# A change to a kernel

A Trainium2 kernel in raw Bass. Each change is traced through the code before it is run; then its result is given, and at the end why.

## The inputs

From the reference program:

~~~python
D_MODEL = 1024
BATCH = 1
SEQ = 512
DEPTH = 2
HEAD_DIM = 64
SB_HEADS = D_MODEL // HEAD_DIM
SW_Q_HEADS = D_MODEL // HEAD_DIM
SW_KV_HEADS = max(1, SW_Q_HEADS // 8)
SW_GROUP = SW_Q_HEADS // SW_KV_HEADS
SW_IN = (SW_Q_HEADS + 2 * SW_KV_HEADS) * HEAD_DIM
WINDOW = 128
BLOCK = 128
ROPE_THETA = 500000.0
ROT_DIM = HEAD_DIM // 4
D_FF = ((8 * D_MODEL // 3 + 255) // 256) * 256
N_MIXERS = 2
N_SB_LAYERS = (DEPTH + 1) // 2
N_SW_LAYERS = DEPTH // 2
EPS = 1e-6
GRID_W = 64
CTX_LEN = 256
A_HEADS = D_MODEL // (2 * HEAD_DIM)
A_WIDTH = A_HEADS * 2 * HEAD_DIM
A_IN_WIDTH = 4 * A_WIDTH
B_HEADS = D_MODEL // HEAD_DIM
B_KV_HEADS = 4
B_GROUP = B_HEADS // B_KV_HEADS
B_WIDTH = B_HEADS * HEAD_DIM
B_KV_WIDTH = B_KV_HEADS * HEAD_DIM
B_IN_WIDTH = 2 * B_WIDTH + 2 * B_KV_WIDTH
MIX_WIDTH = A_WIDTH
Q_BLOCK = 128
BAND = Q_BLOCK + 2 * WINDOW
ROPE_THETA_2 = 10000.0
NORM_EPS = 1e-6
SUBLN_EPS = 1e-5
NEG_INF = -1e30
ATTN_SCALE = HEAD_DIM ** -0.5
N_B_LAYERS = DEPTH // 2
def setup_inputs(seed=0):
    out = dict(first_inputs(seed))
    for name, value in second_inputs(seed + 1).items():
        if name != "x":
            out[name + "_2"] = value
    return out
def setup_inputs(seed=0):
    import zlib
    import numpy as np
    out = dict(_drawn_inputs(seed))
    spreads = {}
    factors = {'sw_q_gain': 8.0,
     'sw_k_gain': 8.0,
     'sw_sinks': 8.0,
     'b_mod_2': 5.761,
     'norm_g_2': 6.971,
     'a_lambda_q1_2': 7.677,
     'a_lambda_k1_2': 8.0,
     'a_subln_g_2': 8.0,
     'b_sink_2': 8.0,
     'final_g_2': 2.732}
    for name, (base, spread) in spreads.items():
        noise = np.random.default_rng([zlib.crc32(name.encode()), seed]).standard_normal(out[name].shape)
        drawn = base * np.exp(spread * noise) if base else spread * noise
        out[name] = __import__('jax').numpy.asarray(drawn.astype(out[name].dtype))
    for name, factor in factors.items():
        out[name] = (out[name] * factor).astype(out[name].dtype)
    return out
~~~

## The kernel

This version passes the check below. Parts that the changes do not touch are left out, as marked.

~~~python
from collections import namedtuple
from contextlib import ExitStack
import numpy as np
import concourse.bass as bass
from concourse import mybir
ALU = mybir.AluOpType
ACT = mybir.ActivationFunctionType
AX_X = mybir.AxisListType.X
F32 = mybir.dt.float32
F32R = mybir.dt.float32r
I32 = mybir.dt.int32
P = 128
D_MODEL = 1024
KT = D_MODEL // P
SEQ = 512
NBLK = SEQ // P
CTX = 256
KEYS = CTX + SEQ
HEAD = 64
# ... lines 20 to 23 left out
SCALE = HEAD ** -0.5
SLOTS = 4
RAWS = 2
START = 1
# ... lines 28 to 35 left out
F_IDENT, F_ROT_SW, F_ROT_AX, F_HEADMEAN, F_MEAN1024, F_MEAN128, F_DUP0, F_DUP1 = range(8)
R_IDENT, R_UPPER, R_ONES, R_SW_PREV, R_CAUSAL, R_B_PREV = range(6)
N_F, N_R = 8, 6
def record(**fields):
    return namedtuple("record", fields)(**fields)
def shape_constants():
    r = np.arange(P)
    row, col = r[:, None], r[None, :]
# ... lines 44 to 68 left out
    rot = (500000.0 ** (-np.arange(0, 16, 2, dtype=np.float64) / 16)).astype(np.float32)
# ... lines 70 to 95 left out
        st = Stage(kind, self.slot0, list(self.uses), **kw)
# ... lines 97 to 99 left out
        st.loop_slot0, st.loop_uses = self.slot0, list(self.uses)
# ... lines 101 to 103 left out
        st.before = dict(self.numbers)
        st.n = {name: self.numbers[name] for name in count}
        for name in count:
            self.numbers[name] += 1
        st.end_slot0, st.end_uses = self.slot0, list(self.uses)
        self.stages.append(st)
def half(st, t, it=0):
    slot = (st.slot0 + t) % SLOTS
    return slot, st.uses[slot] + t // SLOTS + it
def loop_half(st, t, it):
    slot = (st.loop_slot0 + t) % SLOTS
    return slot, st.loop_uses[slot] + it
# ... lines 116 to 134 left out
    norm(48, mod=True, layer=0)
    norm(48, mod=True, layer=0, who="c")
    plan.stage("diff", fixed=4, times=8)
    plan.stage("out", lead=8, w="o0", gated=True, layer=0, ctx=True, count=("res", "cres"))
    norm(56, mod=True, layer=1)
    norm(56, mod=True, layer=1, who="c")
    plan.stage("band", lead=4, fixed=2, times=8)
    plan.stage("out", lead=8, w="o1", gated=True, layer=1, count=("res",))
    norm(64, who="final")
    plan.stage("end")
    return plan
def build_program(nc, a, y_out, debug_after=None, debug_out=None):
    plan = make_plan()
    stages = plan.stages if debug_after is None else plan.stages[:debug_after]
    for st, following in zip(plan.stages, plan.stages[1:] + [None]):
        st.next_kind = following.kind if following else None
# ... lines 151 to 161 left out
             "o0": tiled(a["w_o_2"][0]), "o1": tiled(a["w_o_2"][1])}
    with ExitStack() as ctx:
        def sb(name, shape, dt=F32):
            return ctx.enter_context(nc.sbuf_tensor(name, shape, dt))
        def sem(name):
            return ctx.enter_context(nc.semaphore(name))
        x = sb("x", [P, KT, SEQ])
        xc = sb("xc", [P, KT, CTX])
        act_h, act_l = sb("act_h", [P, KT, SEQ], F32R), sb("act_l", [P, KT, SEQ], F32R)
        raw = sb("raw", [P, RAWS, 1024])
        wh, wl = sb("wh", [P, SLOTS, 1024], F32R), sb("wl", [P, SLOTS, 1024], F32R)
        tmp = sb("tmp", [P, 6, SEQ])
        ssq_c = sb("ssq_c", [P, CTX])
# ... lines 175 to 184 left out
        nlam = sb("nlam", [P, 4])
# ... lines 186 to 188 left out
        st_nm, st_den = sb("st_nm", [P, 2, 4]), sb("st_den", [P, 2, 4])
        def scoped(*tensors):
            with ExitStack() as local:
                return [local.enter_context(nc.sbuf_tensor(n, s, d)) for n, s, d in tensors]
# ... lines 193 to 206 left out
        def windowed(tag, ctx_len, kvs, width):
            keys = ctx_len + SEQ
            names = ["o_h", "o_l", "kdup", "kd_h", "kd_l", "vtok", "vz_h", "vz_l", "q_h", "q_l", "pr",
                     "pt_h", "pt_l", "gs"]
            got = scoped(*[(f"{tag}_{n}", s, d) for n, s, d in (
# ... lines 212 to 214 left out
                ("vz_h", [P, keys // P, 192], F32R), ("vz_l", [P, keys // P, 192], F32R),
                ("q_h", [P, SEQ], F32R), ("q_l", [P, SEQ], F32R),
                ("pr", [P, 2, width], F32),
                ("pt_h", [P, 2, width], F32R), ("pt_l", [P, 2, width], F32R),
                ("gs", [P, 2, SEQ], F32))])
            return record(**dict(zip(names, got)), keys=keys, ctx_len=ctx_len, kvs=kvs)
# ... lines 221 to 234 stand in the diff
        def fconst(i):
            return kf[:, i * P:(i + 1) * P]
        def f32(ap):
            return ap.bitcast(F32)
        def v_of_pair(t):
            return t[:, :, :].rearrange("p b (e n) -> p b e n", n=HEAD)[:, :, 0:4:3, :]
# ... lines 241 to 243 left out
        def by(engine, names, prefix=""):
            got = [sem(prefix + name) for name in names.split()]
            counted[engine] += got
            return got[0] if len(got) == 1 else got
        def family(prefix, **names):
            return {name: by(engine, name, prefix + "_")
                    for engine, listed in names.items() for name in listed.split()}
# ... lines 251 to 259 left out
        xf_done, xlo_done = by("dve", "xf_done xlo_done")
# ... lines 261 to 266 left out
        setup_in, small, tables = sem("setup_in"), sem("small"), sem("tables")
# ... lines 268 to 274 left out
        shared = family("w", pool="zero", pe="dup vtr rot hm sc tr pvd",
                        act="kdc kdh vf vzh qh oh es kc gs qf sqf lnq rr pe pth",
                        dve="kdl vtok vzl ql ol den og t2 rc rp qn mx nm pn ptl rc0")
        totals = {0: "kc gs og", 1: "vf vtr vtok", 2: "zero dup kdc", 4: "kdh kdl",
                  KT: "vzh vzl qh ql oh ol", KT + 1: "qf rot t2 rc rp sqf hm lnq rr qn",
                  2 * KT * NBLK: "sc mx nm pn rc0 den es pe tr pth ptl pvd"}
        totals = {name: total for total, names in totals.items() for name in names.split()}
# ... lines 282 to 288 stand in the diff
            sp.wait_ge(lo_done[slot], START + own)
            if partner is not None:
                sp.wait_ge(lo_done[partner[0]], START + partner[1])
            if not isinstance(n, int) and isinstance(partner[1], int):
                sp.wait_ge(lo_done[slot], START + n)
            dst = raw[:, slot % RAWS, :]
            if len(src.shape) == 3:
                dst = dst.rearrange("p (k n) -> p k n", k=src.shape[1])
            sp.dma_start(dst, src).then_inc(landed[slot], 16)
        def split_hi(act, slot, n):
            act.wait_ge(landed[slot], 16 * n + 16)
            act.wait_ge(product[slot], START + n)
            act.activation(wh[:, slot, :], raw[:, slot % RAWS, :], ACT.Copy).then_inc(hi_done[slot], 1)
        def split_lo(dve, slot, n):
            dve.wait_ge(hi_done[slot], START + n + 1)
            dve.tensor_tensor(wl[:, slot, :], raw[:, slot % RAWS, :], f32(wh[:, slot, :]),
                              ALU.subtract).then_inc(lo_done[slot], 1)
        def three_pass(pe, bank, w_lo, w_hi, r_lo, r_hi, start, stop, skip=False):
            pe.matmul(bank, w_lo, r_hi, start=start, stop=False, skip_group_check=skip)
            pe.matmul(bank, w_hi, r_lo, start=False, stop=False, skip_group_check=skip)
            return pe.matmul(bank, w_hi, r_hi, start=False, stop=stop, skip_group_check=skip)
        def project(pe, slot, n, bank, rh, rl, norm=None, ctx_args=None, ks=range(KT)):
            if 0 in ks:
                pe.wait_ge(lo_done[slot], START + n + 1)
            for k in ks:
                if norm is not None:
                    pe.wait_ge(xlo_done, START + 8 * norm + k + 1)
                last = three_pass(pe, bank, wtile(wl, slot, k), wtile(wh, slot, k), rl[:, k, :],
                                  rh[:, k, :], k == 0, k == KT - 1)
            if ctx_args is not None:
                cbank, ch, cl = ctx_args
                for k in ks:
                    last = three_pass(pe, cbank, wtile(wl, slot, k), wtile(wh, slot, k), cl[:, k, :],
# ... lines 322 to 324 left out
        def square(act, st, n, who="x"):
# ... lines 326 to 333 left out
        def add_square(pool, st, n, who="x"):
            sq, acc, w = (sq_done, acc_done, SEQ) if who == "x" else (csq_done, cacc_done, CTX)
            dst = tmp[:, 4, :] if who == "x" else ssq_c[:, :]
# ... lines 337 to 346 left out
        def ring_partner(st, t, it=0):
# ... lines 348 to 432 left out
        def _(pool):
# ... lines 434 to 453 left out
            for st in stages:
# ... lines 455 to 471 left out
                if st.kind == "sw":
                    pool.dma_start(tmp[:, 4, :].bitcast(I32), a["positions"].to_broadcast([P, SEQ])).then_inc(tables, 16)
                if st.kind in ("diff", "band"):
                    if st.kind == "diff":
                        pool.wait_ge(xlo_done, START + 8 * st.before["norm"])
                    pool.dma_start(tmp[:, 4:6, :], a["axial_table"]).then_inc(tables, 16)
# ... lines 478 to 482 left out
        def pieces(tiles):
            got = []
            for n, (tile, _) in enumerate(tiles):
                if got and n % 4 and got[-1][1] + got[-1][2] == tile:
                    got[-1][2] += 1
# ... lines 488 to 493 stand in the diff
        def run_chunks(engine, chunk):
            with engine.Fori(0, 3) as i:
                for u in range(2):
# ... lines 497 to 500 left out
        def _(pe):
            start(pe, "pe")
            def transposes(bank, src, n):
                for b in range(n):
                    last = pe.transpose(psf[:, bank * SEQ + b * P:bank * SEQ + (b + 1) * P],
                                        src(b), fconst(F_IDENT))
                return last
# ... lines 508 to 518 left out
            def modulation(st):
                pe.wait_ge(sc_done, 1)
                pe.wait_ge(consts_done, 3)
                for l in range(2):
                    with pe.Fori(0, 6) as i:
                        for t in range(4):
# ... lines 525 to 527 left out
                            bank = psf[:, bass.ds(i * 8 + 48 * l + 2 * t, 2)]
                            for k in range(KT):
                                last = three_pass(pe, bank, wtile(wl, slot, k), wtile(wh, slot, k),
                                                  sc_l[:, k, :], sc_h[:, k, :], k == 0, k == KT - 1)
                            last.then_inc(product[slot], 1)
            def norm(st):
# ... lines 534 to 582 left out
                def scores(i, e):
                    pe.wait_ge(B.ql, START + i + 1)
                    pe.wait_ge(B.kl, START + i + 1)
                    pe.wait_ge(B.zout, START + i * 2 + e)
                    pe.wait_ge(B.sub0, START + i * 2 + e)
                    r = slice(HEAD * e, HEAD * e + HEAD)
                    for j in range(NBLK):
                        last = three_pass(pe, psf[:, zoff[j]:zoff[j] + SEQ - j * P],
                                          sbk_l[r, j * P:(j + 1) * P], sbk_h[r, j * P:(j + 1) * P],
                                          sbq_l[r, j * P:], sbq_h[r, j * P:], True, True)
                    last.then_inc(B.z, 1)
# ... lines 594 to 647 left out
            def rope_rotate(w, job, rot, rot_bank, normed):
                if normed:
                    pe.wait_ge(w.qn, job + 1 + w.base.qn)
                else:
                    pe.wait_ge(w.qf, job + 1 + w.base.qf)
                pe.matmul(ps[:, rot_bank, :], fconst(rot), tmp[:, 0, :], start=True,
                          stop=True).then_inc(w.rot, 1)
            def rope(w, job, rot, ms_bank, rot_bank, normed):
                if normed:
                    rope_mean(w, job, ms_bank)
                rope_rotate(w, job, rot, rot_bank, normed)
            def window(st, w, cfg, tiles_of, normed):
# ... lines 660 to 712 left out
                def transposed(c, k):
                    pe.wait_ge(w.pn, c * STEPS + k + 1 + w.base.pn)
                    pe.wait_ge(w.ptl, c * STEPS + k + w.base.ptl)
                    transposes(4, lambda b: cfg.pr[:, k % 2, b * P:(b + 1) * P],
                               len(tiles_of(k // 2))).then_inc(w.tr, 1)
                def values(c, k):
                    j, e = divmod(k, 2)
                    tiles = tiles_of(j)
                    pe.wait_ge(w.ptl, c * STEPS + k + 1 + w.base.ptl)
                    if k == 0:
                        pe.wait_ge(w.vzl, c + 1 + w.base.vzl)
                        pe.wait_ge(w.ol, c + w.base.ol)
                    for b, (tile, _) in enumerate(tiles):
                        v = slice(HEAD * (1 - e), HEAD * (1 - e) + P)
                        last = three_pass(pe, ps[:, 7, j * P:(j + 1) * P], cfg.vz_l[:, tile, v],
                                          cfg.vz_h[:, tile, v], cfg.pt_l[:, e, b * P:(b + 1) * P],
                                          cfg.pt_h[:, e, b * P:(b + 1) * P],
                                          e == 0 and b == 0, e == 1 and b == len(tiles) - 1)
                    last.then_inc(w.pvd, 1)
# ... lines 732 to 765 left out
                rope(w, cfg.kvs // 2, rot, 5, 6, normed)
                if has_ctx:
                    gate(0)
# ... lines 769 to 830 stand in the diff
                        pe.wait_ge(xup_done, START + i * 4 + (8 * r + t - 3))
                        if st.ctx:
                            pe.wait_ge(cup_done, START + i * 4 + (8 * st.n["cres"] + t - 3))
                        project(pe, *half(st, t, i), ps[:, t, :], oh, ol,
                                ctx_args=(ps[:, 4 + t, 0:CTX], actc_h, actc_l) if st.ctx else None)
            def end():
                pe.wait_ge(xf_done, START + 8 * stages[-1].before["norm"])
# ... lines 838 to 857 left out
                    window(st, W["bw"], bw, band_tiles, False)
# ... lines 859 to 863 left out
        def _(act):
# ... lines 865 to 1014 left out
            def rope(w, job, bank, normed, slot, n, used=None):
                act.wait_ge(product[slot], START + n + 1)
                act.wait_ge(w.rp, job + w.base.rp)
                if used is not None:
                    act.wait_ge(*used)
                act.activation(tmp[:, 0, :], ps[:, bank, :], ACT.Copy).then_inc(w.qf, 1)
                if normed:
                    act.activation(tmp[:, 1, :], ps[:, bank, :], ACT.Square).then_inc(w.sqf, 1)
# ... lines 1023 to 1027 left out
            def window(st, w, cfg, tiles_of, normed):
# ... lines 1029 to 1067 left out
                def exponentials(c, k):
                    n, e, W = c * STEPS + k, k % 2, len(tiles_of(k // 2)) * P
                    act.wait_ge(w.nm, n + 1 + w.base.nm)
                    act.wait_ge(w.tr, c * STEPS + max(k - 1, 0) + w.base.tr)
                    act.activation(cfg.pr[:, e, 0:W], psf[:, 1024 * e:1024 * e + W], ACT.Exp,
                                   bias=st_nm[:, 0, e:e + 1], scale=SCALE,
                                   accum_out=st_den[:, 0, e:e + 1]).then_inc(w.pe, 1)
                    act.activation(st_den[:, 1, e:e + 1], sinks[:, which, bass.ds(c * 2 + e, 1)], ACT.Exp,
                                   bias=st_nm[:, 0, e:e + 1]).then_inc(w.es, 1)
# ... lines 1077 to 1088 left out
                def chunk(i, u, more_queries):
# ... lines 1090 to 1120 left out
                    if has_ctx:
                        act.wait_ge(w.og, 1 + w.base.og)
                        act.wait_ge(w.og, c + 1 + w.base.og)
                        act.activation(cfg.o_h[:, c, :], tmp[:, 1, :], ACT.Copy).then_inc(w.oh, 1)
                    else:
                        act.wait_ge(w.pvd, 1 + w.base.pvd)
                        act.wait_ge(w.pvd, c * STEPS + STEPS + w.base.pvd)
                        act.activation(cfg.o_h[:, c, :], ps[:, 7, :], ACT.Copy).then_inc(w.oh, 1)
# ... lines 1129 to 1132 left out
                if has_ctx:
                    split_hi(act, *loop_half(st, 0, 1))
                    gate(0, 0)
# ... lines 1136 to 1181 stand in the diff
                    act.activation(tmp[:, 0, :], ps[:, 0, :], ACT.Ln, bias=eps_t[:, 1:2]).then_inc(w.oln, 1)
                    act.activation(tmp[:, 1, 0:CTX], ps[:, 1, 0:CTX], ACT.Ln, bias=eps_t[:, 1:2]).then_inc(w.oln, 1)
# ... lines 1184 to 1194 stand in the diff
                    if n < 6 or more(st):
                        split_hi(act, *half(st, n + 2))
                    square(act, st, n)
# ... lines 1198 to 1201 left out
            def end():
                for b in range(NBLK):
                    act.wait_ge(etr_done, 2 * b + 1)
                    act.activation(yrows[:, b, 0:SEQ], ps[:, 2 * b, :], ACT.Copy).then_inc(rows_out, 1)
# ... lines 1206 to 1222 left out
                    window(st, W["bw"], bw, band_tiles, False)
# ... lines 1224 to 1228 left out
        def _(dve):
# ... lines 1230 to 1235 left out
            def setup():
# ... lines 1237 to 1239 left out
                for col, value in enumerate((EPS, SUBLN_EPS, float(np.pi / 2), 1.0)):
                    last = dve.memset(eps_t[:, col:col + 1], value)
# ... lines 1242 to 1356 left out
            def stick_breaking(st):
# ... lines 1358 to 1374 left out
                def diagonals(t, which, op, before, g, done):
                    dve.wait_ge(before, START + g + 1)
                    for j, col in enumerate((0, 512, 1024, 896)):
                        last = dve.tensor_tensor(t[:, col:col + P], t[:, col:col + P], diag[:, which, :], op)
# ... lines 1379 to 1396 left out
                def pair(i, nxt):
# ... lines 1398 to 1416 left out
                    dve.tensor_tensor(o_l[:, i, :], ps[:, 5, :], f32(o_h[:, i, :]), ALU.subtract).then_inc(B.ol, 1)
# ... lines 1418 to 1424 left out
                with dve.Fori(0, 7) as i:
                    pair(i, True)
                pair(7, False)
            def rope_scale(w, job, gain):
# ... lines 1429 to 1435 stand in the diff
                dve.tensor_tensor(tmp[:, 3, :], ps[:, rot_bank, :], tmp[:, 5, :], ALU.mult).then_inc(w.t2, 1)
# ... lines 1437 to 1443 stand in the diff
                link(dve.tensor_copy(t5, t4.bitcast(I32)))
                link(dve.tensor_scalar(t5, t5, inv_freq[:, 0:1], None, ALU.mult))
                link(dve.tensor_scalar(t0, t5, float(1 / (2 * np.pi)), ROUND, ALU.mult, ALU.add))
                link(dve.tensor_scalar(t0, t0, ROUND, None, ALU.subtract))
# ... lines 1448 to 1451 left out
            def window(st, w, cfg, tiles_of, normed):
# ... lines 1453 to 1455 left out
                dve.wait_ge(xlo_done, START + 8 * st.before["norm"])
# ... lines 1457 to 1475 left out
                def maximum(c, k):
                    n, e, W = c * STEPS + k, k % 2, len(tiles_of(k // 2)) * P
                    dve.wait_ge(w.sc, n + 1 + w.base.sc)
                    dve.tensor_reduce(st_den[:, 1, 2 + e:3 + e], psf[:, 1024 * e:1024 * e + W],
                                      AX_X, ALU.max, negate=True).then_inc(w.mx, 1)
# ... lines 1481 to 1509 left out
                def chunk(i, u, more_queries):
# ... lines 1511 to 1550 left out
                    dve.wait_ge(w.pvd, c * STEPS + STEPS + w.base.pvd)
                    if has_ctx:
                        dve.tensor_tensor(tmp[:, 1, :], ps[:, 7, :], cfg.gs[:, u, :], ALU.mult).then_inc(w.og, 1)
                        dve.wait_ge(w.oh, c + 1 + w.base.oh)
                        dve.tensor_tensor(cfg.o_l[:, c, :], tmp[:, 1, :], f32(cfg.o_h[:, c, :]),
                                          ALU.subtract).then_inc(w.ol, 1)
                    else:
                        dve.wait_ge(w.oh, c + 1 + w.base.oh)
                        dve.tensor_tensor(cfg.o_l[:, c, :], ps[:, 7, :], f32(cfg.o_h[:, c, :]),
                                          ALU.subtract).then_inc(w.ol, 1)
                dve.wait_ge(w.zero, 2 + w.base.zero)
                if normed:
                    rope_scale(w, cfg.kvs // 2, vec[:, 89:90])
                query(0)
                if has_ctx:
                    split_lo(dve, *loop_half(st, 0, 1))
# ... lines 1567 to 1639 stand in the diff
                for n in range(KT):
                    if n < 6 or more(st):
                        split_lo(dve, *half(st, n + 2))
                    residual(st, n, n % 4, mod[:, st.layer, 16 + n, 0:1] if st.gated else 1.0, *half(st, n))
# ... lines 1644 to 1665 left out
                    window(st, W["bw"], bw, band_tiles, False)
# ... lines 1667 to 1687 left out
~~~

## The check

Each version is built for the chip and then run in the instruction-level simulator with its race detector on. The run must end, and the outputs must be finite and agree with the reference within bounds. A version can fail by a data race, a semaphore race, a deadlock, NaN or inf, wrong values, a read of memory that it has not written, or a refusal by the build. The simulator fills memory that was never written with NaN and refuses most reads of bytes that still belong to an earlier tile.

## Change 1, to the kernel above

~~~diff
--- before.py
+++ after.py
@@ -221,14 +221,14 @@
         sw = windowed("sw", 0, 2, 256)
         bw = windowed("bw", CTX, 4, 640)
         actc_h, actc_l = scoped(("actc_h", [P, KT, CTX], F32R), ("actc_l", [P, KT, CTX], F32R))
-        (_, _, ao_h, ao_l, oc, aq_h, aq_l, ak_h, ak_l, av_h, av_l, apr, apt_h, apt_l) = scoped(
+        (_, _, ao, oc, aq, ak, av, ag, aq_h, aq_l, ak_h, ak_l, av_h, av_l, apr, apt_h, apt_l) = scoped(
             ("a_pad_h", [P, KT, CTX], F32R), ("a_pad_l", [P, KT, CTX], F32R),
-            ("ao_h", [P, KT, SEQ], F32R), ("ao_l", [P, KT, SEQ], F32R), ("oc", [P, KT, CTX], F32),
+            ("ao", [P, KT, SEQ], F32), ("oc", [P, KT, CTX], F32),
+            ("aq", [P, KEYS], F32), ("ak", [P, KEYS], F32), ("av", [P, KEYS], F32), ("ag", [P, KEYS], F32),
             ("aq_h", [P, KEYS], F32R), ("aq_l", [P, KEYS], F32R),
             ("ak_h", [P, KEYS], F32R), ("ak_l", [P, KEYS], F32R),
-            ("av_h", [P, KEYS // P, P], F32R), ("av_l", [P, KEYS // P, P], F32R),
-            ("apr", [P, 2, KEYS], F32),
-            ("apt_h", [P, KEYS // P, P], F32R), ("apt_l", [P, KEYS // P, P], F32R))
+            ("av_h", [P, KEYS], F32R), ("av_l", [P, KEYS], F32R),
+            ("apr", [P, 2, KEYS], F32), ("apt_h", [P, KEYS], F32R), ("apt_l", [P, KEYS], F32R))
         (yt, yrows) = scoped(("yt", [P, KT, SEQ], F32), ("yrows", [P, NBLK, D_MODEL], F32))
         ps = ctx.enter_context(nc.psum_tensor("ps", [P, 8, SEQ], F32))
         psf = ps[:, :, :].rearrange("p b f -> p (b f)")
@@ -282,7 +282,7 @@
         zeros = record(**dict.fromkeys(totals, START))
         W = {"sw": record(**shared, base=zeros),
              "bw": record(**shared, base=record(**{name: START + totals[name] for name in totals}))}
-        A = record(**family("a", pe="vtr oms rot sc tr pvd",
+        A = record(**family("a", pe="first vtr oms rot sc tr pvd",
                    act="qh kh vf vh gsc osq osqc or_ orc fh oln qf pe pth",
                    dve="ql kl vl rc1 pn0 on onc og ogc fl t2 rc rp mx nm pn ptl rc0"), base=zeros)
         def load(sp, src, slot, n, partner, own=0):
@@ -488,6 +488,10 @@
                 else:
                     got.append([n * P, tile, 1])
             return got
+        DIFF_BANKS = ((ps[:, 3, :], ps[:, 4, 0:CTX]), (ps[:, 5, :], ps[:, 6, CTX:]),
+                      (ps[:, 3, :], ps[:, 4, 0:CTX]), (ps[:, 5, :], ps[:, 6, CTX:]))
+        DIFF_STEPS = 6
+        DIFF_GAPS = ((2, 2), (2, 2), (4, 2), (4, 2), (4, 2), (4, 2))
         STEPS = 2 * NBLK
         def next_chunk(i, u):
             return (i * 2 + 1, i, 1) if u == 0 else (i * 2 + 2, i + 1, 0)
@@ -769,62 +773,90 @@
                 run_chunks(pe, chunk)
             def differential(st):
                 w = A
-                pe.wait_ge(xlo_done, START + 8 * st.before["norm"])
-                with pe.Fori(0, 8) as h:
-                    pe.wait_ge(w.fl, START + h)
-                    for t in range(4):
-                        project(pe, *loop_half(st, t, h), ps[:, t, :], act_h, act_l,
-                                ctx_args=(ps[:, 4 + t, 0:CTX], actc_h, actc_l))
-                    rope(w, h * 2, F_ROT_AX, None, 0, False)
-                    rope(w, h * 2 + 1, F_ROT_AX, None, 1, False)
+                def unit(h, t, ks):
+                    if 0 in ks:
+                        pe.wait_ge(*((w.vf, START + h), (w.gsc, START + h), (w.rp, START + 2 * h + 1),
+                                     (w.rp, START + 2 * h + 2))[t])
+                    bank, ctx_bank = DIFF_BANKS[t]
+                    project(pe, *loop_half(st, t, h), bank, act_h, act_l,
+                            ctx_args=(ctx_bank, actc_h, actc_l), ks=ks)
+                def rotate(h, t):
+                    rope_rotate(w, 2 * h + t, F_ROT_AX, (3, 5)[t], False)
+                def scores(h, j):
+                    if j == 0:
+                        pe.wait_ge(w.ql, START + h + 1)
+                        pe.wait_ge(w.kl, START + h + 1)
+                        pe.wait_ge(w.vl, START + h + 1)
+                    else:
+                        pe.wait_ge(w.ptl, START + h * DIFF_STEPS + j)
+                    q = slice(j * P, (j + 1) * P)
+                    for e, c0, c1 in (((0, 0, CTX), (1, 0, CTX)) if j < 2 else
+                                      ((0, SEQ, KEYS), (0, 0, SEQ), (1, CTX, KEYS), (1, 0, CTX))):
+                        r = slice(HEAD * e, HEAD * e + HEAD)
+                        if j >= 2 and (e, c0) == (1, 0):
+                            pe.wait_ge(w.first, START + h * 4 + (j - 1))
+                        last = three_pass(pe, psf[:, KEYS * e + c0:KEYS * e + c1], aq_l[r, q], aq_h[r, q],
+                                          ak_l[r, c0:c1], ak_h[r, c0:c1], True, True)
+                        if j >= 2 and (e, c0) == (0, SEQ):
+                            last.then_inc(w.first, 1)
+                    last.then_inc(w.sc, 1)
+                def transposed(h, j):
+                    pe.wait_ge(w.pn, START + h * DIFF_STEPS + j + 1)
+                    transposes(0, lambda b: apr[:, 0, b * P:(b + 1) * P], 2 if j < 2 else 6).then_inc(w.tr, 1)
+                def values(h, j):
+                    nt = 2 if j < 2 else 6
+                    pe.wait_ge(w.ptl, START + h * DIFF_STEPS + j + 1)
+                    if j == 0:
+                        pe.wait_ge(w.gsc, START + h + 1)
+                        pe.wait_ge(w.on, START + h)
+                        pe.wait_ge(w.onc, START + h)
+                    dst = ps[:, 6, j * P:(j + 1) * P] if j < 2 else ps[:, 7, (j - 2) * P:(j - 1) * P]
+                    for b in range(nt):
+                        t = slice(b * P, (b + 1) * P)
+                        last = three_pass(pe, dst, av_l[:, t], av_h[:, t], apt_l[:, t], apt_h[:, t],
+                                          b == 0, b == nt - 1)
+                    last.then_inc(w.pvd, 1)
+                def head(h, more_heads):
+                    todo = [(t, k) for t in range(4) for k in range(KT)]
+                    def gap(n):
+                        if more_heads:
+                            part, rest = todo[:n], todo[n:]
+                            todo[:] = rest
+                            for t in range(4):
+                                ks = [k for t2, k in part if t2 == t]
+                                if ks:
+                                    unit(h + 1, t, ks)
                     pe.wait_ge(w.vf, START + h + 1)
-                    vf = apr[:, :, :].rearrange("p a b -> p (a b)")
-                    transposes(2, lambda b: vf[:, b * P:(b + 1) * P], 2)
-                    for b in range(2, 6):
-                        last = pe.transpose(psf[:, 6 * SEQ + (b - 2) * P:6 * SEQ + (b - 1) * P],
-                                            vf[:, b * P:(b + 1) * P], fconst(F_IDENT))
-                    last.then_inc(w.vtr, 1)
-                    pe.wait_ge(w.ql, START + h + 1)
-                    pe.wait_ge(w.kl, START + h + 1)
-                    pe.wait_ge(w.vl, START + h + 1)
-                    pe.wait_ge(w.gsc, START + h + 1)
-                    def scores(j):
-                        if j:
-                            pe.wait_ge(w.pe, START + h * 12 + 2 * j)
-                        keys = CTX if j < 2 else KEYS
-                        for e in range(2):
-                            r = slice(HEAD * e, HEAD * e + HEAD)
-                            for c0 in range(0, keys, SEQ):
-                                n = min(SEQ, keys - c0)
-                                last = three_pass(pe, psf[:, 1024 * e + c0:1024 * e + c0 + n],
-                                                  aq_l[r, j * P:(j + 1) * P], aq_h[r, j * P:(j + 1) * P],
-                                                  ak_l[r, c0:c0 + n], ak_h[r, c0:c0 + n], True, True)
-                        last.then_inc(w.sc, 1)
-                    def values(j):
-                        nt = 2 if j < 2 else 6
-                        pe.wait_ge(w.pn, START + h * 6 + j + 1)
-                        pe.wait_ge(w.ptl, START + h * 6 + j)
-                        transposes(4, lambda b: apr[:, 0, b * P:(b + 1) * P], nt).then_inc(w.tr, 1)
-                        pe.wait_ge(w.ptl, START + h * 6 + j + 1)
-                        dst = ps[:, 6, j * P:(j + 1) * P] if j < 2 else ps[:, 7, (j - 2) * P:(j - 1) * P]
-                        for b in range(nt):
-                            last = three_pass(pe, dst, av_l[:, b, :], av_h[:, b, :], apt_l[:, b, :],
-                                              apt_h[:, b, :], b == 0, b == nt - 1)
-                        last.then_inc(w.pvd, 1)
-                    scores(0)
-                    for j in range(6):
-                        if j < 5:
-                            scores(j + 1)
-                        values(j)
-                    pe.wait_ge(w.osq, START + h + 1)
+                    pe.wait_ge(w.oln, START + 2 * h)
+                    transposes(0, lambda b: av[:, b * P:(b + 1) * P], 6).then_inc(w.vtr, 1)
+                    scores(h, 0)
+                    for j in range(DIFF_STEPS):
+                        gap(DIFF_GAPS[j][0])
+                        transposed(h, j)
+                        if more_heads and j in (2, 3):
+                            rotate(h + 1, j - 2)
+                        gap(DIFF_GAPS[j][1])
+                        if j + 1 < DIFF_STEPS:
+                            scores(h, j + 1)
+                        values(h, j)
                     pe.wait_ge(w.osqc, START + h + 1)
                     pe.matmul(ps[:, 0, :], fconst(F_MEAN128), tmp[:, 0, :], start=True, stop=True)
                     pe.matmul(ps[:, 1, 0:CTX], fconst(F_MEAN128), tmp[:, 1, 0:CTX], start=True,
                               stop=True).then_inc(w.oms, 1)
+                pe.wait_ge(xlo_done, START + 8 * st.before["norm"])
+                unit(0, 0, range(KT))
+                unit(0, 1, range(KT))
+                rotate(0, 0)
+                rotate(0, 1)
+                unit(0, 2, range(KT))
+                unit(0, 3, range(KT))
+                with pe.Fori(0, 7) as h:
+                    head(h, True)
+                head(7, False)
             def out_projection(st):
                 r = st.n["res"]
                 oh, ol, ready, count = {"sb": (o_h, o_l, B.ol, 8), "sw": (sw.o_h, sw.o_l, W["sw"].ol, 8),
-                                        "o0": (ao_h, ao_l, A.fl, 8 + 8), "o1": (bw.o_h, bw.o_l, W["bw"].ol, 8 + 8)}[st.w]
+                                        "o0": (act_h, act_l, A.fl, 8 + 8), "o1": (bw.o_h, bw.o_l, W["bw"].ol, 8 + 8)}[st.w]
                 pe.wait_ge(ready, START + count)
                 with pe.Fori(0, 2) as i:
                     for t in range(4):
@@ -1136,46 +1168,53 @@
                 run_chunks(act, chunk)
             def differential(st):
                 w = A
-                vf = apr[:, :, :].rearrange("p a b -> p (a b)")
-                with act.Fori(0, 8) as h:
-                    split_hi(act, *loop_half(st, 2, h))
-                    split_hi(act, *loop_half(st, 3, h))
-                    for t, (fh, done) in enumerate(((aq_h, w.qh), (ak_h, w.kh))):
-                        rope(w, h * 2 + t, t, False, *loop_half(st, t, h))
-                        act.activation(fh[:, 0:CTX], ps[:, 4 + t, 0:CTX], ACT.Copy).then_inc(done, 1)
-                        act.wait_ge(w.rp, START + h * 2 + (t + 1))
-                        act.activation(fh[:, CTX:KEYS], tmp[:, 3, :], ACT.Copy).then_inc(done, 1)
-                        split_hi(act, *loop_half(st, t, h + 1))
-                    slot, n = loop_half(st, 2, h)
+                def taken(h, t):
+                    bank, ctx_bank = DIFF_BANKS[t]
+                    slot, n = loop_half(st, t, h)
                     act.wait_ge(product[slot], START + n + 1)
-                    act.activation(vf[:, 0:CTX], ps[:, 6, 0:CTX], ACT.Copy)
-                    act.activation(vf[:, CTX:KEYS], ps[:, 2, :], ACT.Copy).then_inc(w.vf, 1)
+                    if t < 2:
+                        act.wait_ge((w.ql, w.kl)[t], START + h)
+                        act.activation((aq, ak)[t][:, 0:CTX], ctx_bank, ACT.Copy)
+                        act.wait_ge(w.rp, START + 2 * h + t)
+                        act.activation(tmp[:, 0, :], bank, ACT.Copy).then_inc(w.qf, 1)
+                    else:
+                        act.wait_ge(w.vtr, START + h)
+                        act.activation(av[:, 0:CTX], ctx_bank, ACT.Copy)
+                        act.activation(av[:, CTX:KEYS], bank, ACT.Copy).then_inc(w.vf, 1)
+                def exponentials(h, j):
+                    W = CTX if j < 2 else KEYS
+                    act.wait_ge(w.nm, START + h * DIFF_STEPS + j + 1)
+                    act.wait_ge(w.tr, START + h * DIFF_STEPS + j)
+                    for e in range(2):
+                        act.activation(apr[:, e, 0:W], psf[:, KEYS * e:KEYS * e + W], ACT.Exp,
+                                       bias=st_nm[:, 0, e:e + 1], scale=SCALE,
+                                       accum_out=st_den[:, 0, e:e + 1]).then_inc(w.pe, 1)
+                def head(h, more_heads):
+                    act.wait_ge(w.sc, START + h * DIFF_STEPS)
+                    act.wait_ge(w.rp, START + 2 * h + 2)
+                    act.activation(aq_h[:, :], aq[:, :], ACT.Copy).then_inc(w.qh, 1)
+                    act.activation(ak_h[:, :], ak[:, :], ACT.Copy).then_inc(w.kh, 1)
                     act.wait_ge(w.vtr, START + h + 1)
-                    act.activation(av_h[:, 0:2, :].rearrange("p a b -> p (a b)"), ps[:, 2, 0:CTX], ACT.Copy)
-                    act.activation(av_h[:, 2:6, :].rearrange("p a b -> p (a b)"), ps[:, 6, :],
-                                   ACT.Copy).then_inc(w.vh, 1)
+                    act.wait_ge(w.pvd, START + h * DIFF_STEPS)
+                    act.activation(av_h[:, :], psf[:, 0:KEYS], ACT.Copy).then_inc(w.vh, 1)
                     slot, n = loop_half(st, 3, h)
                     act.wait_ge(product[slot], START + n + 1)
-                    act.activation(tmp[:, 2, :], ps[:, 3, :], ACT.Silu)
-                    act.activation(ssq_c[:, :], ps[:, 7, 0:CTX], ACT.Silu).then_inc(w.gsc, 1)
-                    def max_exp(j):
+                    act.wait_ge(w.ogc, START + h)
+                    act.activation(ag[:, 0:CTX], DIFF_BANKS[3][1], ACT.Silu)
+                    act.activation(ag[:, CTX:KEYS], DIFF_BANKS[3][0], ACT.Silu).then_inc(w.gsc, 1)
+                    for j in range(DIFF_STEPS):
                         W = CTX if j < 2 else KEYS
-                        act.wait_ge(w.nm, START + h * 6 + j + 1)
-                        act.wait_ge(w.tr, START + h * 6 + j)
-                        for e in range(2):
-                            act.activation(apr[:, e, 0:W], psf[:, 1024 * e:1024 * e + W], ACT.Exp,
-                                           bias=st_nm[:, 0, e:e + 1], scale=SCALE,
-                                           accum_out=st_den[:, 0, e:e + 1]).then_inc(w.pe, 1)
-                    max_exp(0)
-                    for j in range(6):
-                        nt = 2 if j < 2 else 6
-                        act.wait_ge(w.tr, START + h * 6 + j + 1)
-                        act.wait_ge(w.pvd, START + h * 6 + j)
-                        act.activation(apt_h[:, 0:nt, :].rearrange("p a b -> p (a b)"),
-                                       psf[:, 4 * SEQ:4 * SEQ + nt * P], ACT.Copy).then_inc(w.pth, 1)
-                        if j < 5:
-                            max_exp(j + 1)
-                    act.wait_ge(w.pvd, START + h * 6 + 6)
+                        exponentials(h, j)
+                        if more_heads and j in (2, 3, 4):
+                            taken(h + 1, j - 2)
+                        act.wait_ge(w.tr, START + h * DIFF_STEPS + j + 1)
+                        act.wait_ge(w.pvd, START + h * DIFF_STEPS + j)
+                        act.activation(apt_h[:, 0:W], psf[:, 0:W], ACT.Copy).then_inc(w.pth, 1)
+                        if more_heads and j < 2:
+                            split_hi(act, *loop_half(st, 2 + j, h + 1))
+                        if more_heads and j >= 4:
+                            split_hi(act, *loop_half(st, j - 4, h + 2))
+                    act.wait_ge(w.pvd, START + h * DIFF_STEPS + DIFF_STEPS)
                     act.activation(tmp[:, 0, :], ps[:, 7, :], ACT.Square).then_inc(w.osq, 1)
                     act.activation(tmp[:, 1, 0:CTX], ps[:, 6, 0:CTX], ACT.Square).then_inc(w.osqc, 1)
                     act.wait_ge(w.oms, START + h + 1)
@@ -1184,11 +1223,19 @@
                     act.wait_ge(w.oln, START + h * 2 + 2)
                     act.activation(tmp[:, 0, :], tmp[:, 0, :], ACT.Exp, scale=-0.5).then_inc(w.or_, 1)
                     act.activation(tmp[:, 1, 0:CTX], tmp[:, 1, 0:CTX], ACT.Exp, scale=-0.5).then_inc(w.orc, 1)
-                    act.wait_ge(w.og, START + 1)
-                    act.wait_ge(w.og, START + h + 1)
-                    act.activation(ao_h[:, h, :], tmp[:, 3, :], ACT.Copy).then_inc(w.fh, 1)
+                split_hi(act, *loop_half(st, 2, 0))
+                split_hi(act, *loop_half(st, 3, 0))
+                taken(0, 0)
+                taken(0, 1)
+                split_hi(act, *loop_half(st, 0, 1))
+                split_hi(act, *loop_half(st, 1, 1))
+                taken(0, 2)
+                with act.Fori(0, 7) as h:
+                    head(h, True)
+                head(7, False)
                 for k in range(KT):
                     act.wait_ge(w.ogc, START + 8)
+                    act.activation(act_h[:, k, :], ao[:, k, :], ACT.Copy).then_inc(w.fh, 1)
                     act.activation(actc_h[:, k, :], oc[:, k, :], ACT.Copy).then_inc(w.fh, 1)
             def out_projection(st):
                 for n in range(KT):
@@ -1429,7 +1476,7 @@
                 dve.wait_ge(w.rr, job + 1 + w.base.rr)
                 dve.scalar_tensor_tensor(tmp[:, 0, :], tmp[:, 0, :], gain, tmp[:, 2, :], ALU.mult,
                                          ALU.mult).then_inc(w.qn, 1)
-            def rope(w, job, rot_bank, split=None):
+            def rope(w, job, rot_bank, split=None, dst=tmp[:, 3, :]):
                 dve.wait_ge(w.rot, job + 1 + w.base.rot)
                 if split is not None:
                     dve.wait_ge(*split)
@@ -1437,7 +1484,7 @@
                 dve.tensor_tensor(tmp[:, 0, :], tmp[:, 0, :], tmp[:, 4, :], ALU.mult).then_inc(w.rc, 1)
                 dve.wait_ge(w.t2, job + 1 + w.base.t2)
                 dve.wait_ge(w.rc, job + 1 + w.base.rc)
-                dve.tensor_tensor(tmp[:, 3, :], tmp[:, 3, :], tmp[:, 0, :], ALU.add).then_inc(w.rp, 1)
+                dve.tensor_tensor(dst, tmp[:, 3, :], tmp[:, 0, :], ALU.add).then_inc(w.rp, 1)
             def angles():
                 dve.wait_ge(tables, 16)
                 t4, t5, t0 = tmp[:, 4, :], tmp[:, 5, :], tmp[:, 0, :]
@@ -1567,73 +1614,78 @@
                 run_chunks(dve, chunk)
             def differential(st):
                 w = A
-                dve.wait_ge(tables, 16 * 2)
-                with dve.Fori(0, 8) as h:
-                    split_lo(dve, *loop_half(st, 2, h))
-                    split_lo(dve, *loop_half(st, 3, h))
-                    for t, (fh, fl, hi, done) in enumerate(((aq_h, aq_l, w.qh, w.ql), (ak_h, ak_l, w.kh, w.kl))):
-                        dve.wait_ge(hi, START + h * 2 + 1)
-                        dve.tensor_tensor(fl[:, 0:CTX], ps[:, 4 + t, 0:CTX], f32(fh[:, 0:CTX]), ALU.subtract)
-                        rope(w, h * 2 + t, t, ((w.fl, START + h), (w.ql, START + h + 1))[t])
-                        dve.wait_ge(hi, START + h * 2 + 2)
-                        dve.tensor_tensor(fl[:, CTX:KEYS], tmp[:, 3, :], f32(fh[:, CTX:KEYS]),
-                                          ALU.subtract).then_inc(done, 1)
-                        split_lo(dve, *loop_half(st, t, h + 1))
+                def rotated(h, t):
+                    rope(w, 2 * h + t, (3, 5)[t], ((w.ql, w.kl)[t], START + h), (aq, ak)[t][:, CTX:KEYS])
+                def maximum(h, j):
+                    W = CTX if j < 2 else KEYS
+                    n = h * DIFF_STEPS + (j + 1)
+                    dve.wait_ge(w.sc, START + n)
+                    dve.tensor_reduce(st_den[:, 1, 2:4], psf[:, 0:2 * KEYS].rearrange("p (e n) -> p e n", e=2)[:, :, 0:W],
+                                      AX_X, ALU.max, negate=True).then_inc(w.mx, 1)
+                    dve.wait_ge(w.mx, START + n)
+                    dve.tensor_scalar(st_nm[:, 0, 0:2], st_den[:, 1, 2:4], SCALE, None, ALU.mult).then_inc(w.nm, 1)
+                def combine(h, j):
+                    W = CTX if j < 2 else KEYS
+                    n = h * DIFF_STEPS + (j + 1)
+                    dve.wait_ge(w.pe, START + 2 * n)
+                    dve.reciprocal(st_nm[:, 0, 2:4], st_den[:, 0, 0:2]).then_inc(w.rc0, 1)
+                    dve.wait_ge(w.rc0, START + n)
+                    dve.tensor_scalar(st_nm[:, 1, 2:3], st_nm[:, 0, 3:4], nlam[:, 3:4], None,
+                                      ALU.mult).then_inc(w.rc1, 1)
+                    dve.wait_ge(w.rc1, START + n)
+                    dve.tensor_scalar(apr[:, 1, 0:W], apr[:, 1, 0:W], st_nm[:, 1, 2:3], None,
+                                      ALU.mult).then_inc(w.pn0, 1)
+                    dve.wait_ge(w.pn0, START + n)
+                    dve.scalar_tensor_tensor(apr[:, 0, 0:W], apr[:, 0, 0:W], st_nm[:, 0, 2:3],
+                                             apr[:, 1, 0:W], ALU.mult, ALU.add).then_inc(w.pn, 1)
+                def head(h, more_heads):
+                    dve.wait_ge(w.qh, START + h + 1)
+                    dve.tensor_tensor(aq_l[:, :], aq[:, :], f32(aq_h[:, :]), ALU.subtract).then_inc(w.ql, 1)
+                    dve.wait_ge(w.kh, START + h + 1)
+                    dve.tensor_tensor(ak_l[:, :], ak[:, :], f32(ak_h[:, :]), ALU.subtract).then_inc(w.kl, 1)
                     dve.wait_ge(w.vh, START + h + 1)
-                    dve.tensor_tensor(av_l[:, 0:2, :].rearrange("p a b -> p (a b)"), ps[:, 2, 0:CTX],
-                                      f32(av_h[:, 0:2, :].rearrange("p a b -> p (a b)")), ALU.subtract)
-                    dve.tensor_tensor(av_l[:, 2:6, :].rearrange("p a b -> p (a b)"), ps[:, 6, :],
-                                      f32(av_h[:, 2:6, :].rearrange("p a b -> p (a b)")),
-                                      ALU.subtract).then_inc(w.vl, 1)
-                    def maximum(j):
+                    dve.tensor_tensor(av_l[:, :], psf[:, 0:KEYS], f32(av_h[:, :]), ALU.subtract).then_inc(w.vl, 1)
+                    maximum(h, 0)
+                    for j in range(DIFF_STEPS):
                         W = CTX if j < 2 else KEYS
-                        dve.wait_ge(w.sc, START + h * 6 + (j + 1))
-                        dve.tensor_reduce(st_den[:, 1, 2:4],
-                                          psf[:, 0:2048].rearrange("p (e n) -> p e n", e=2)[:, :, 0:W],
-                                          AX_X, ALU.max, negate=True).then_inc(w.mx, 1)
-                        dve.wait_ge(w.mx, START + h * 6 + (j + 1))
-                        dve.tensor_scalar(st_nm[:, 0, 0:2], st_den[:, 1, 2:4], SCALE, None, ALU.mult).then_inc(w.nm, 1)
-                    def combine(j):
-                        W = CTX if j < 2 else KEYS
-                        n = h * 6 + (j + 1)
-                        dve.wait_ge(w.pe, START + h * 12 + 2 * (j + 1))
-                        dve.reciprocal(st_nm[:, 0, 2:4], st_den[:, 0, 0:2]).then_inc(w.rc0, 1)
-                        dve.wait_ge(w.rc0, START + n)
-                        dve.tensor_scalar(st_nm[:, 1, 2:3], st_nm[:, 0, 3:4], nlam[:, 3:4], None,
-                                          ALU.mult).then_inc(w.rc1, 1)
-                        dve.wait_ge(w.rc1, START + n)
-                        dve.tensor_scalar(apr[:, 1, 0:W], apr[:, 1, 0:W], st_nm[:, 1, 2:3], None,
-                                          ALU.mult).then_inc(w.pn0, 1)
-                        dve.wait_ge(w.pn0, START + n)
-                        dve.scalar_tensor_tensor(apr[:, 0, 0:W], apr[:, 0, 0:W], st_nm[:, 0, 2:3],
-                                                 apr[:, 1, 0:W], ALU.mult, ALU.add).then_inc(w.pn, 1)
-                    maximum(0)
-                    for j in range(6):
-                        nt = 2 if j < 2 else 6
-                        combine(j)
-                        dve.wait_ge(w.pth, START + h * 6 + (j + 1))
-                        dve.tensor_tensor(apt_l[:, 0:nt, :].rearrange("p a b -> p (a b)"),
-                                          psf[:, 4 * SEQ:4 * SEQ + nt * P],
-                                          f32(apt_h[:, 0:nt, :].rearrange("p a b -> p (a b)")),
+                        combine(h, j)
+                        dve.wait_ge(w.pth, START + h * DIFF_STEPS + (j + 1))
+                        dve.tensor_tensor(apt_l[:, 0:W], psf[:, 0:W], f32(apt_h[:, 0:W]),
                                           ALU.subtract).then_inc(w.ptl, 1)
-                        if j < 5:
-                            maximum(j + 1)
+                        if more_heads:
+                            if j < 2:
+                                split_lo(dve, *loop_half(st, 2 + j, h + 1))
+                            elif j < 4:
+                                rotated(h + 1, j - 2)
+                            else:
+                                split_lo(dve, *loop_half(st, j - 4, h + 2))
+                        if j + 1 < DIFF_STEPS:
+                            maximum(h, j + 1)
                     dve.wait_ge(w.or_, START + h + 1)
                     dve.scalar_tensor_tensor(tmp[:, 3, :], ps[:, 7, :], gain_a[:, 0:1], tmp[:, 0, :], ALU.mult,
                                              ALU.mult).then_inc(w.on, 1)
                     dve.wait_ge(w.orc, START + h + 1)
                     dve.scalar_tensor_tensor(tmp[:, 1, CTX:2 * CTX], ps[:, 6, 0:CTX], gain_a[:, 0:1],
                                              tmp[:, 1, 0:CTX], ALU.mult, ALU.mult).then_inc(w.onc, 1)
-                    dve.wait_ge(w.gsc, START + h + 1)
                     dve.wait_ge(w.on, START + h + 1)
-                    dve.tensor_tensor(tmp[:, 3, :], tmp[:, 3, :], tmp[:, 2, :], ALU.mult).then_inc(w.og, 1)
+                    dve.tensor_tensor(ao[:, h, :], tmp[:, 3, :], ag[:, CTX:KEYS], ALU.mult).then_inc(w.og, 1)
                     dve.wait_ge(w.onc, START + h + 1)
-                    dve.tensor_tensor(oc[:, h, :], tmp[:, 1, CTX:2 * CTX], ssq_c[:, :], ALU.mult).then_inc(w.ogc, 1)
-                    dve.wait_ge(w.fh, START + h + 1)
-                    dve.tensor_tensor(ao_l[:, h, :], tmp[:, 3, :], f32(ao_h[:, h, :]),
+                    dve.tensor_tensor(oc[:, h, :], tmp[:, 1, CTX:2 * CTX], ag[:, 0:CTX], ALU.mult).then_inc(w.ogc, 1)
+                dve.wait_ge(tables, 16 * 2)
+                split_lo(dve, *loop_half(st, 2, 0))
+                split_lo(dve, *loop_half(st, 3, 0))
+                rotated(0, 0)
+                rotated(0, 1)
+                split_lo(dve, *loop_half(st, 0, 1))
+                split_lo(dve, *loop_half(st, 1, 1))
+                with dve.Fori(0, 7) as h:
+                    head(h, True)
+                head(7, False)
+                for k in range(KT):
+                    dve.wait_ge(w.fh, START + 2 * k + 1)
+                    dve.tensor_tensor(act_l[:, k, :], ao[:, k, :], f32(act_h[:, k, :]),
                                       ALU.subtract).then_inc(w.fl, 1)
-                for k in range(KT):
-                    dve.wait_ge(w.fh, START + 8 + k + 1)
+                    dve.wait_ge(w.fh, START + 2 * k + 2)
                     dve.tensor_tensor(actc_l[:, k, :], oc[:, k, :], f32(actc_h[:, k, :]),
                                       ALU.subtract).then_inc(w.fl, 1)
             def out_projection(st):
~~~

### Trace

1. Hunks in order.
- Allocation: `ao_h/ao_l` become fp32 `ao`; fp32 `aq`, `ak`, `av`, `ag` are added; `av_h`, `av_l`, `apt_*` become flat `[P, KEYS]`.
- Semaphores: `a_first` is added on PE.
- Constants: `DIFF_BANKS`, `DIFF_STEPS = 6`, `DIFF_GAPS`.
- PE `differential`: next head's projections are spread through this head; scores go to banks 0-2, transposes to 0-1, values to 6-7. `out_projection` reads `act_h/act_l` for `o0`.
- ACT `differential`: `taken`, `exponentials`, `head`, with final splits into `act_h` and `actc_h`.
- DVE: `rope` gains `dst`; `rotated`, `maximum`, `combine`, `head`, and final splits into `act_l` and `actc_l`.

2. Space, bytes per partition. New: pads 16384, `ao` 16384, `oc` 8192, four fp32 12288, six halves 18432, `apr` 6144, `apt` 6144, in all 83968. The old list adds to 88064, so the region shrinks. The pads still cover `actc_h/actc_l`.

3. Does any score write cross a bank? `KEYS * e + c0` gives 512:768 (bank 1), 0:512 (bank 0), 1024:1536 (bank 2) and 768:1024 (bank 1). For `j < 2` it is 0:256 and 768:1024. None crosses. The maximum's view, stride 768 over 1536 columns, matches.

4. Bank 1 takes writes from partitions 0-63 (e=0) and 64-127 (e=1), which are different row tiles. The Trainium skill's PSUM page says two such writes into one bank can collide. `first` is incremented on the e=0 write and awaited before the e=1 write: START+4h+(j-1). At h=0, j=2 the count is START+1; at h=7, j=5 it is START+32. Both are exact. For `j < 2` the two use banks 0 and 1.

5. Do gaps cover 32 projection steps? 4+4+6+6+6+6 = 32. Unit 0 is items 0-7 (j=0,1); unit 1 is 8-15 (j=2 and first gap of j=3); unit 2 is 16-23 (j=3 and first gap of j=4); unit 3 is 24-31 (second gap of j=4, and j=5).

6. Bank 6 suspicion: `values` with `start` clears the bits of the whole bank, and could break the open ctx group in 6[256:]. `values` writes bank 6 only at j=0,1, when just unit 0 (banks 3, 4) is in progress. Units 1 and 3 run at j≥2, when `values` writes bank 7. The earlier values keep their data, since only bits are cleared. No group is broken.

7. Reuse of banks 3-6. Unit 0 of h+1 waits `vf` START+h+1, after ACT's copy of unit 2 of head h. Unit 1 waits `gsc` START+h+1, after Silu read banks 5 and 6. Unit 2 waits `rp` for job 2(h+1), unit 3 for job 2(h+1)+1. Rotation into bank 3 or 5 waits `qf`, which follows both ACT copies in order. `values(h, 0)` waits `gsc`, `on` and `onc`, so Silu and the DVE reads of banks 6 and 7 are over. ACT's Silu waits `ogc` START+h, so DVE is not in bank 6 with it.

8. Banks 0-2. The `av` transposes wait `oln` START+2h. `scores(h, 0)` waits `vl`; later scores wait `ptl` of the step before. `transposed` waits `pn`, hence both `pe` increments, so score reads are finished. The mean matmuls follow `values(h, 5)`, which waited the last `ptl`. The removed PE wait on `osq` is covered because ACT issues `osqc` later on a strict FIFO.

9. Deadlock question at j=2. PE: gap, `transposed`, `rotate(h+1, 0)` needing `qf`. ACT: exponentials(2), then `taken(h+1, 0)`, needing unit 0's product (j=1), `ql` and the old `rp`, all met. Then ACT waits `tr(2)`, already issued ahead of the rotation. DVE: combine, `ptl`, `rotated`, then maximum(3). PE issues scores(3) afterwards. At j=3 PE's first gap completes unit 1 and starts unit 2, which needs `rp` from j=2; DVE reaches it without scores(3)'s successors. ACT `taken(h+1, 1)` needs that same `rp`. At j=4 `taken(h+1, 2)` needs items up to 23, in the first gap. No cycle.

10. Weight slots. Prelude: 2@0, 3@0, 0@1, 1@1. Head h: 2@h+1, 3@h+1, 0@h+2, 1@h+2. At h=6 this ends 2@7, 3@7, 0@8, 1@8; head 7 splits nothing. The removed loop ended with 0@8 and 1@8 as well, in the same order, so loads with two raw buffers see the same sequence on both ACT and DVE. `split_hi` 0@h+2 at j=4 needs unit 0 of h+1, done at j=1. Slot 1 at j=5 needs unit 1, done at j=3. The product increment for a partial `ks` is in left-out lines.

11. Split operands. `aq[:, 0:CTX]` is written by ACT and later read by ACT; the wait `rp` START+2h+2 depends on a later `qf`, so it has landed. `aq_h` and `ak_h` are overwritten after `sc` START+6h; `av_h` after `pvd` START+6h. `av` is overwritten after `vtr` START+h+1. `rotated` writes `aq[:, CTX:]` after `ql` START+h for its own head number, that is, after the previous head was split.

12. tmp. `taken(h+1, 0)` rewrites `tmp[:, 0, :]`, last read by `on` of head h-1; ACT had waited `ogc`. `taken(h+1, 1)` waits the first rope's `rp`. `osq` comes after nm(4), which DVE issues after rotated(h+1, 1). `tmp[:, 3, :]` is rewritten at j=2, after `og` of the previous head, which precedes the waited `ogc` on a FIFO engine.

13. Removed DVE wait on `gsc` before `ag` is read: `or_` is later on ACT's FIFO than the Silu, and DVE waits `or_` START+h+1. The next overwrite of `ag` waits `ogc`.

14. `apr` waits `tr`, `apt_h` waits the previous `pvd`, `apt_l` waits `pth`. `values` waits `ptl` of its own step. Each is counted 6h+j consistently.

15. End. ACT waits `ogc` START+8; all projections are then over, so `act_h` may be rewritten. `fh` steps 2k+1 and 2k+2 match the two copies; `fl` reaches START+16, what `out_projection` awaits. May the following norm overwrite `act_h` early? Its mean needs residuals from all eight projections; the exact waits are left out. Pool's zeroing of the overlaid `bw` region is also guarded in left-out lines.

16. Operand legality: SBUF fp32 or PSUM fp32 inputs, one PSUM input per DVE instruction, and `three_pass` matmul pairs both F32R. The transpose of `av` is fp32 with fp32 identity. One semaphore more; the total cannot be formed.

17. Weighing: nothing printed fails. The riskiest access is the split ctx group in bank 6 beside the context values, closed by `DIFF_GAPS` keeping units 1 and 3 at j≥2, and the two row tiles in bank 1, closed by `pe.wait_ge(w.first, ...)`. The residual risk is in unseen lines. The forecast is a pass.

Verdict before the run: it passes the check (chance of passing: 84 in 100).

### Result

The version passed the check.

## Why change 1 passed

A near version failed with a data race:

~~~text
PsumBankConflict: PSUM bank conflict (core 0): PE WRITE(ps) and the earlier PE WRITE(ps) both use PSUM bank 1, partitions 0-31, and nothing orders them: the earlier instruction is PE instruction #10534 and engine PE is only synchronized with PE instructions through #10516. PSUM collision: two Tensor Engine matmuls from different row tiles (stationary operands at SBUF partitions 0 and 64, tiling mode 64x128) write the same PSUM bank quadrant (partitions 0-127 and 0-127) without ordering. The PE array runs different row tiles of one tiling mode concurrently; on trn2 this is NRT error 1004 (PSUM_COLLISION) at 4 or more fp32 columns per matmul and silently wrong sums at 1-2 columns.
[cut]
~~~

From that version to this one:

~~~diff
--- before.py
+++ after.py
@@ -283,5 +283,5 @@
         W = {"sw": record(**shared, base=zeros),
              "bw": record(**shared, base=record(**{name: START + totals[name] for name in totals}))}
-        A = record(**family("a", pe="vtr oms rot sc tr pvd",
+        A = record(**family("a", pe="first vtr oms rot sc tr pvd",
                    act="qh kh vf vh gsc osq osqc or_ orc fh oln qf pe pth",
                    dve="ql kl vl rc1 pn0 on onc og ogc fl t2 rc rp mx nm pn ptl rc0"), base=zeros)
@@ -791,10 +791,13 @@
                         pe.wait_ge(w.ptl, START + h * DIFF_STEPS + j)
                     q = slice(j * P, (j + 1) * P)
-                    for e in range(2):
+                    for e, c0, c1 in (((0, 0, CTX), (1, 0, CTX)) if j < 2 else
+                                      ((0, SEQ, KEYS), (0, 0, SEQ), (1, CTX, KEYS), (1, 0, CTX))):
                         r = slice(HEAD * e, HEAD * e + HEAD)
-                        cuts = (0, CTX) if j < 2 else (0, CTX, KEYS) if e else (0, SEQ, KEYS)
-                        for c0, c1 in zip(cuts, cuts[1:]):
-                            last = three_pass(pe, psf[:, KEYS * e + c0:KEYS * e + c1], aq_l[r, q], aq_h[r, q],
-                                              ak_l[r, c0:c1], ak_h[r, c0:c1], True, True)
+                        if j >= 2 and (e, c0) == (1, 0):
+                            pe.wait_ge(w.first, START + h * 4 + (j - 1))
+                        last = three_pass(pe, psf[:, KEYS * e + c0:KEYS * e + c1], aq_l[r, q], aq_h[r, q],
+                                          ak_l[r, c0:c1], ak_h[r, c0:c1], True, True)
+                        if j >= 2 and (e, c0) == (0, SEQ):
+                            last.then_inc(w.first, 1)
                     last.then_inc(w.sc, 1)
                 def transposed(h, j):
~~~

The easiest break is PSUM bank 1 in `scores` for `j >= 2`. With `KEYS * e + c0`, e=0 keys 512:768 fill columns 512:768, and e=1 keys 0:256 fill 768:1024. Both lie in bank 1. The operands are sliced by `r`, so one matmul reads partitions 0-63 and the other 64-127, which are two row tiles.

The near version walked `cuts`, so e=0's bank 1 piece came directly before e=1's, with nothing between them. Its message names that kind of pair: stationary operands at partitions 0 and 64, bank 1, no ordering.

This version writes bank 1 first, `(0, SEQ, KEYS)`, and puts `then_inc(w.first, 1)` on its last matmul. It then writes banks 0 and 2, and waits `START + h * 4 + (j - 1)` before `(1, 0, CTX)`. Four increments per head make the count exact: START+1 at h=0, j=2 and START+32 at h=7, j=5. For `j < 2` the halves use banks 0 and 1. Between steps, `pe.wait_ge(w.ptl, ...)` orders one step's writes against the next.

The rule is on the Trainium skill's PSUM page: software must order two row tiles that write one bank. The message states the same.

On a chip. No chip run of this version is shown, and a pass in the simulator leaves that open.

The trace in hindsight. The forecast was right. Step 4 decided it: it placed both writes in bank 1, named the row tiles and counted `first` to START+32; step 8 supplies the `ptl` wait between score steps. The recount agrees elsewhere: 83968 against 88064 bytes, gaps summing to 32, `fl` reaching START+16. Steps 10 and 15 rested partly on left-out lines: the `product` increment for partial `ks`, the next norm's waits and Pool's zeroing of the overlaid `bw` region. Step 16 could not total the semaphores. The pass settles these doubts for the simulator and the build only.

To carry over. When score halves from partitions 0-63 and 64-127 are packed at a stride that is not a whole number of banks, compute each piece's bank. Where two row tiles of one tiling mode share one, look for something that orders the second write after the first, such as a semaphore from the first write's last matmul that is awaited before the second, or an explicit drain.
